# A change to a kernel

A Trainium2 kernel in raw Bass. Each change is traced through the code before it is run; then its result is given, and at the end why.

## The inputs

From the reference program:

~~~python
D_MODEL = 1024
BATCH = 1
SEQ = 1024
DEPTH = 1
CHUNK = 64
N_MEM = 256
EPS = 1e-6
GDN_HEADS = 4
GDN_DK = 128
GDN_DV = 128
CONV_K = 4
DSA_HEADS = 8
DSA_HD = 64
IDX_HEADS = 16
IDX_HD = 64
TOPK_MAX = 256
XA_HEADS = 4
XA_HD = 128
D_FF = ((8 * D_MODEL + 3 * 256 - 1) // (3 * 256)) * 256
GDN_KEY_DIM = GDN_HEADS * GDN_DK
GDN_VAL_DIM = GDN_HEADS * GDN_DV
GDN_CONV_CH = 2 * GDN_KEY_DIM + GDN_VAL_DIM
DSA_DIM = DSA_HEADS * DSA_HD
IDX_Q_DIM = IDX_HEADS * IDX_HD
IN_SPLITS = (GDN_CONV_CH, GDN_VAL_DIM, GDN_HEADS, GDN_HEADS,
             DSA_DIM, DSA_DIM, DSA_DIM, IDX_Q_DIM, IDX_HD, IDX_HEADS)
D_IN = GDN_CONV_CH + GDN_VAL_DIM + 2 * GDN_HEADS + 3 * DSA_DIM + IDX_Q_DIM + IDX_HD + IDX_HEADS
D_MIX = GDN_VAL_DIM + DSA_DIM
XA_DIM = XA_HEADS * XA_HD
kernel_name = "hybrid_gdn_dsa_memxattn_block"
_drawn_inputs = setup_inputs
def setup_inputs(seed: int = 0) -> dict:
    key = jax.random.key(seed)
    ks = jax.random.split(key, 24)
    f32 = jnp.float32
    def dense(k, fan_in, fan_out):
        return jax.random.normal(k, (DEPTH, fan_in, fan_out), f32) * fan_in ** -0.5
    def gain(k, n):
        return 1.0 + 0.02 * jax.random.normal(k, (DEPTH, n), f32)
    x = jax.random.normal(ks[0], (BATCH, SEQ, D_MODEL), f32)
    mem = jax.random.normal(ks[1], (BATCH, N_MEM, D_MODEL), f32)
    dt = jnp.exp(jax.random.uniform(ks[6], (DEPTH, GDN_HEADS), f32, np.log(1e-3), np.log(1e-1)))
    return {
        "x": x,
        "mem": mem,
        "g_mix": gain(ks[2], D_MODEL),
        "w_in": dense(ks[3], D_MODEL, D_IN),
        "conv_w": jax.random.normal(ks[4], (DEPTH, CONV_K, GDN_CONV_CH), f32) * CONV_K ** -0.5,
        "a_log": jnp.log(jax.random.uniform(ks[5], (DEPTH, GDN_HEADS), f32, 1.0, 16.0)),
        "dt_bias": dt + jnp.log(-jnp.expm1(-dt)),
        "g_gdn_out": gain(ks[7], GDN_DV),
        "g_q_dsa": gain(ks[8], DSA_HD),
        "g_k_dsa": gain(ks[9], DSA_HD),
        "w_out": dense(ks[10], D_MIX, D_MODEL),
        "g_xattn": gain(ks[11], D_MODEL),
        "g_mem": gain(ks[12], D_MODEL),
        "w_xq": dense(ks[13], D_MODEL, XA_DIM),
        "w_xkv": dense(ks[14], D_MODEL, 2 * XA_DIM),
        "g_xq": gain(ks[15], XA_HD),
        "g_xk": gain(ks[16], XA_HD),
        "w_xo": dense(ks[17], XA_DIM, D_MODEL),
        "g_ffn": gain(ks[18], D_MODEL),
        "w_gu": dense(ks[19], D_MODEL, 2 * D_FF),
        "w_down": dense(ks[20], D_FF, D_MODEL),
    }
def setup_inputs(seed=0):
    import zlib
    import numpy as np
    out = dict(_drawn_inputs(seed))
    spreads = {}
    factors = {'g_gdn_out': 6.555,
     'g_q_dsa': 8.0,
     'g_k_dsa': 8.0,
     'g_xattn': 8.0,
     'g_mem': 8.0,
     'g_xq': 8.0,
     'g_xk': 8.0,
     'g_ffn': 4.264}
    for name, (base, spread) in spreads.items():
        noise = np.random.default_rng([zlib.crc32(name.encode()), seed]).standard_normal(out[name].shape)
        drawn = base * np.exp(spread * noise) if base else spread * noise
        out[name] = __import__('jax').numpy.asarray(drawn.astype(out[name].dtype))
    for name, factor in factors.items():
        out[name] = (out[name] * factor).astype(out[name].dtype)
    return out
~~~

## The kernel

This version passes the check below. Parts that the changes do not touch are left out, as marked.

~~~python
from contextlib import ExitStack
import concourse.bass as bass
from concourse import mybir
F32 = mybir.dt.float32
F32R = mybir.dt.float32r
I32 = mybir.dt.int32
ALU = mybir.AluOpType
ACT = mybir.ActivationFunctionType
AX = mybir.AxisListType.X
P = 128
SEQ, D, N_MEM = 1024, 1024, 256
CHUNK = 64
KT = D // P
TT = SEQ // P
BANK = 512
HALVES = SEQ // BANK
EPS = 1e-6
GH, GD = 4, 128
SH, SD = 8, 64
# ... lines 20 to 28 left out
EOFF = [P * t * (t + 1) // 2 for t in range(TT + 1)]
# ... lines 30 to 33 left out
RING = 3
WHOLE = [(0, BANK), (BANK, BANK)]
# ... lines 36 to 38 left out
        self.sem, self.names, self.n = sem, list(names), 0
# ... lines 40 to 42 left out
    def mark(self, ins, name, rnd=0):
        self.n += 1
        assert self.n == self.value(name, rnd), (name, rnd, self.n)
        ins.then_inc(self.sem, 1)
        return ins
    def wait(self, eng, name, rnd=0):
        eng.wait_ge(self.sem, self.value(name, rnd))
def chunks(n):
    return [(c, min(BANK, n - c)) for c in range(0, n, BANK)]
def build_layer(nc, x, mem, g_mix, w_in, conv_w, a_log, dt_bias, g_gdn_out, g_q_dsa, g_k_dsa, w_out,
                g_xattn, g_mem, w_xq, w_xkv, g_xq, g_xk, w_xo, g_ffn, w_gu, w_down, out):
    ctx = ExitStack()
    with ctx:
# ... lines 56 to 58 left out
        def sem(name):
            return ctx.enter_context(nc.semaphore(name))
        def steps(name, names):
            return Steps(sem(name), names)
        ps = ctx.enter_context(nc.psum_tensor("ps", [P, 8, BANK], F32))
# ... lines 64 to 85 left out
        eps_t = small("eps_t", 2)
# ... lines 87 to 90 left out
        count = small("count", 8)
# ... lines 92 to 94 left out
        sd = small("sd", 128)
        rs = small("rs", 128)
# ... lines 97 to 117 left out
        WR = at("WR", [P, RING, 1024], 20)
        WS = at("WS", [P, RING, 2, 1024], 32, F32R)
        HS = at("HS", [P, 2, KT, SEQ], 56, F32R)
        X = at("X", [P, TT, D], 120)
# ... lines 122 to 130 left out
        cacc = at("cacc", [P, 2, SEQ], 195)
# ... lines 132 to 134 left out
        kdec, vb, wTt = (blk[:, :, 2 * i * BANK:2 * (i + 1) * BANK] for i in range(3))
# ... lines 136 to 141 left out
        gam = at("gam", [P, 2, BANK], 108)
        dM = at("dM", [P, BANK], 112)
        gU = at("gU", [P, BANK], 114)
        S = at("S", [P, 2, BANK], 116)
# ... lines 146 to 152 left out
        kD = at("kD", [P, 4, SEQ], 136)
        sqd = at("sqd", [P, SEQ], 186)
        sdH = at("sdH", [P, BANK], 186)
# ... lines 156 to 188 left out
        N_Z = len(units)
        units += [cols_of(w_in0, C_Z + a * P) for a in range(4)]
        units += [cols_of(w_in0, C_DQ + a * P) for a in range(12)]
        N_OUT = len(units)
# ... lines 193 to 200 left out
        ups, pairs, freed = {}, {}, []
# ... lines 202 to 215 left out
        w_split = sem("w_split")
        unit_done = sem("unit_done")
# ... lines 218 to 220 left out
        up_freed = sem("up_freed")
# ... lines 222 to 225 left out
        met = sem("met")
        meetings = [0, 0, 0]
        def meet(i, eng):
            meetings[i] += 1
            eng.drain().then_inc(met, 1)
            eng.wait_ge(met, 3 * meetings[i])
# ... lines 232 to 250 left out
        def norm_act(act, m, after=None):
# ... lines 252 to 315 left out
        def up_pe(pe, n, src, spans, ncol=P, between=None, second=None):
# ... lines 317 to 320 left out
            for half, (c, w) in enumerate(spans):
                if half and second:
                    second()
                acc = ps[0:ncol, 2 * (m % 2) + half, 0:w]
                for k in range(KT):
                    hi, lo = (WS[:, n % RING, s, k * ncol:(k + 1) * ncol] for s in (0, 1))
# ... lines 327 to 332 left out
        def up_bank(n, half):
            return ps[:, 2 * (ups[n] % 2) + half, :]
        def down_pe(pe, slots, split, blk, lhs, ready, after=None, third=None):
            for r in range(4):
                for s in range(2):
# ... lines 338 to 341 left out
                    for q in range(4):
# ... lines 343 to 349 left out
                        acc = ps[:, 4 + q, :]
# ... lines 351 to 359 left out
        def down_dve(dve, blk, first=False, after=None):
# ... lines 361 to 381 left out
        spilled = [sem("spilled0"), sem("spilled1")]
# ... lines 383 to 391 left out
        norm1 = Norm("n1", X, TT, HS, lambda e, t: e.wait_ge(x_in[t // 2], 16))
        nm_ss, nm_sd, nm_rs, nm_xn, nm_tr, nm_ev = (sem("nm_" + x) for x in ("ss", "sd", "rs", "xn", "tr", "ev"))
# ... lines 394 to 397 left out
        norm2 = Norm("n2", X, TT, HS, lambda e, t: e.wait_ge(down_add, 16 * 3 + 2 * t + 2),
                     last=TT - 2)
        norm3 = Norm("n3", X, TT, HS, lambda e, t: e.wait_ge(down_add, 16 * 5 + 2 * t + 2), last=TT - 2)
        LV = range(1, 6)
        g0p = steps("g0_pe", ["sums"] + [f"st{u}" for u in range(8)] + ["cols"])
# ... lines 403 to 414 stand in the diff
        tp = steps("gpost_pe", [f"tr{i}" for i in range(TT)])
        T_ON = 6
        td = steps("gpost_dve", ["e0", "r0"] + [f"on0{h}" for h in range(2)] + [f"y{i}" for i in range(T_ON)]
# ... lines 418 to 420 left out
        qk_in = [sem(f"qk_in{i}") for i in range(3)]
        D_UNITS = [4, 5, 6, 7, 0, 1, 2, 3]
        d0p = steps("d0_pe", [f"st{u}" for u in D_UNITS] + [f"bc{e}" for e in range(16)])
        d0a = steps("d0_act", [f"sq{u}" for u in D_UNITS] + ["sd"])
        d0d = steps("d0_dve", ["rs"] + [f"n{e}" for e in range(16)])
# ... lines 426 to 455 left out
        xu_done, xu_ev, xsq, xst, xsd, xrs = (sem("xq_" + x) for x in ("half", "evac", "sq", "sums", "sd", "rs"))
# ... lines 457 to 459 left out
        xo_, xohi, xolo = sem("xa_o"), sem("xa_ohi"), sem("xa_olo")
        f_sil, f_prod, f_hi, f_lo = sem("ff_silu"), sem("ff_prod"), sem("ff_hi"), sem("ff_lo")
        f_half = sem("ff_half")
# ... lines 463 to 480 stand in the diff
                if c < 12:
                    b, parts = c // 4 + 1, PREP[4 * (c % 4):4 * (c % 4) + 4]
                    prep(b, parts[0])
                    run(to_state, c)
                    prep(b, parts[1])
                    run(from_state, c)
                    prep(b, parts[2])
                    run(out, c)
                    prep(b, parts[3])
                else:
                    tail(2 * (c - 12))
                    run(to_state, c)
# ... lines 493 to 499 stand in the diff
            def load(n, view=None, split_at=None):
                if n >= RING:
                    sp.wait_ge(w_split, n + 1 - RING)
                slot = n % RING
# ... lines 504 to 519 left out
            for i in range(4):
                sp.dma_start(X[:, 2 * i:2 * i + 2, :], xv[:, 2 * i:2 * i + 2, :]).then_inc(x_in[i], 16)
# ... lines 522 to 529 left out
            for hh in range(2):
                rows, h = slice(CHUNK * hh, CHUNK * hh + CHUNK), slice(2 * hh, 2 * hh + 2)
                sp.dma_start(dtB[rows, :], dt_bias[0:1, h].to_broadcast([CHUNK, 2])).then_inc(row_in, 16)
                sp.dma_start(alB[rows, :], a_log[0:1, h].to_broadcast([CHUNK, 2])).then_inc(row_in, 16)
# ... lines 534 to 540 left out
            xka.wait(sp, "v1")
            sp.dma_start(kv_dram[:, :], kv0[:, :, :].rearrange("p a c -> p (a c)")).then_inc(kv_out, 16)
            for n in range(RING + 2, N_OUT + 2 * RING - 1):
                load(n)
# ... lines 545 to 555 stand in the diff
            ta.wait(sp, f"q{TT - 1}")
            sp.dma_start(gB[:, :], g_xattn[0:1, :].to_broadcast([P, D])).then_inc(gB_in, 16)
            load(N_OUT + 2 * RING - 1)
            sp.wait_ge(lg, 2 * len(duos))
            for i in (2, 3):
                sp.dma_start(X[:, 2 * i:2 * i + 2, :], xv[:, 2 * i:2 * i + 2, :]).then_inc(x_in[i], 16)
            sp.wait_ge(pvd, len(duos))
            for i in (0, 1):
                sp.dma_start(X[:, 2 * i:2 * i + 2, :], xv[:, 2 * i:2 * i + 2, :]).then_inc(x_in[i], 16)
# ... lines 565 to 573 left out
            with sp.Fori(0, FFG) as g:
                for j in range(PER):
                    slot = (N_FF + j) % RING
                    sp.wait_ge(w_split, g * PER + (N_FF + j + 1 - RING))
# ... lines 578 to 583 left out
            for t in range(TT):
                sp.wait_ge(down_add, 16 * (PAIRS_FF + FFG - 1) + 2 * t + 2)
                sp.dma_start(out[0, t * P:(t + 1) * P, :], X[:, t, :]).then_inc(out_sem, 16)
            sp.wait_ge(out_sem, 16 * TT)
        @block.gpsimd
        def _(pool):
# ... lines 590 to 606 left out
            def split(n_split, slot, land, free, cols):
# ... lines 608 to 610 left out
                hi, lo, w = WS[:, slot, 0, 0:cols], WS[:, slot, 1, 0:cols], WR[:, slot, 0:cols]
                pool.tensor_tensor(hi, w, bc(zero1[:, 0:1], [P, cols]), ALU.add).then_inc(w_hi, 1)
                pool.wait_ge(w_hi, n_split + 1)
                pool.tensor_tensor(lo, w, hi.bitcast(F32), ALU.subtract).then_inc(w_split, 1)
            def split_of(n):
                free = None
                if n >= RING:
                    kind, count = freed[n - RING]
                    free = {"up": (unit_done, count), "first": (first_done, count), "pair": (down_out, 16 * count)}[kind]
                split(n, n % RING, landed_at[n], free, KT * N_SMALL if n == 0 else 1024)
# ... lines 621 to 631 left out
            for r in (0, CHUNK):
                rows = slice(r, r + CHUNK)
# ... lines 634 to 639 left out
                    step(pool.memset(lev, 1.0))
                    select(lev, [[-2 * w, nb], [0, w]], 0, 1)
                    select(lev, [[2 * w, nb], [0, w]], w - 1, -1)
# ... lines 643 to 649 stand in the diff
            def mask_of(m):
                return bc(m.unsqueeze(1), [P, 8, CHUNK])
            def gates(b):
# ... lines 653 to 660 stand in the diff
            def level(b, s):
                gl.mark(pool.tensor_tensor(v8(gam[:, s % 2, :]), v8(Am[:, :]),
# ... lines 663 to 681 stand in the diff
                    if b < 0:
                        gates(0)
                    ga.wait(pool, "gam", b + 1)
                    gl.wait(pool, "dM", b + 1)
                    gl.mark(pool.tensor_tensor(gam[:, 0, :], gam[:, 0, :], dM[:, :], ALU.mult), "gD", b + 1)
            def decayed(c):
# ... lines 688 to 693 stand in the diff
                                            bc(last.unsqueeze(3), [P, 2, 2, P]), ALU.mult), "Sl", c)
            gdn_order(prep, lambda h: None, to_state=decayed)
            pool.wait_ge(masks_made, 1)
            split_of(N_OUT + RING - 1)
            for i, (t, a) in enumerate(duos):
                for hp in range(2):
# ... lines 700 to 702 left out
                    pool.tensor_tensor(p, p, bc(sm8[:, 16 + j % 8:17 + j % 8], [P, (t + 1) * P]), ALU.mult).then_inc(nrm, 1)
# ... lines 704 to 745 left out
        def _(pe):
# ... lines 747 to 785 left out
            xka.wait(pe, "v1")
# ... lines 787 to 818 left out
            for u in range(2, 12):
                up_pe(pe, N_QKV + u, HS, WHOLE)
                if u == 3:
                    pe.wait_ge(consts, 2)
                    g0d.wait(pe, "g")
# ... lines 824 to 830 stand in the diff
                    g0a.wait(pe, f"sq{u}")
                    for half in range(HALVES):
                        g, j = 2 * (u % 2) + half, u // 2
# ... lines 834 to 837 left out
                if 5 <= v < 13:
                    u = D_UNITS[v - 5]
                    d0a.wait(pe, f"sq{u}")
# ... lines 841 to 845 left out
                    d0p.mark(mm, f"st{u}")
                if v == 11:
                    g0a.wait(pe, "rows")
# ... lines 849 to 855 stand in the diff
                        r = slice(CHUNK * par, CHUNK * par + CHUNK)
                        mm = fn(ul, par, r)
                return mm
            def prep(b, part):
                B = b % 2
                if part == "next" and b < 3:
                    if b >= 0:
                        ga.wait(pe, "y5", b)
                    gl.wait(pe, "gU", b + 1)
                    gp.mark(pe.matmul(ps[:, 0, :], Mblk[:, :], gU[:, :], start=True, stop=True), "diff", b + 1)
                elif part == "gq":
                    if b:
                        ga.wait(pe, "w1", b - 1)
                    def gq(bank, src):
                        def fn(ul, par, r):
                            c0 = (4 * b + ul // 2) * P + par * CHUNK
                            c = slice(c0, c0 + CHUNK)
                            return pe.matmul(ps[r, bank, ul * CHUNK:(ul + 1) * CHUNK], both(4, ul % 2)[:, c],
                                             both(src, ul % 2)[:, c], start=True, stop=True)
                        return fn
                    per_unit(b, gq(2, 4))
# ... lines 877 to 891 stand in the diff
                                              ident[:, :])
                        gp.mark(mm, f"{part}{j}", b)
                elif part[0] in "yz":
# ... lines 895 to 899 left out
                    if part[0] == "y":
                        gl.wait(pe, f"X{s}", b)
                        gd.wait(pe, f"T{s - 1}", b)
                        gp.mark(tri(0, gam[:, s % 2, :], Tm[:, :]), f"y{s}", b)
                    else:
                        ga.wait(pe, f"y{s}", b)
                        if s > 1:
                            gd.wait(pe, f"TT{s - 1}", b)
                        else:
                            gl.wait(pe, "TT0", b)
                        if s < 5:
                            mm = tri(2, TTm[:, B, :], Ym[:, :])
                        else:
                            mm = tri(1, Ym[:, :], TTm[:, B, :])
                        gp.mark(mm, f"z{s}", b)
                elif part == "w":
                    gd.wait(pe, "TT5", b)
                    for ul in range(8):
                        for par in range(2):
# ... lines 919 to 922 left out
                            if ul == 7:
                                gp.mark(mm, f"w{par}", b)
            def new_v(c):
                b = c // 4
# ... lines 927 to 932 stand in the diff
                    qa_.wait(pe, "qs", c - 2)
                for ul, hl, hh, r in pairs_of(c):
                    mm = pe.matmul(ps[r, 4, hl * P:(hl + 1) * P], TTm[r, B, ul * CHUNK:(ul + 1) * CHUNK],
                                   vb[r, B, ul * P:(ul + 1) * P], start=(hl == 0), stop=(c == 0 and hl == 1),
                                   skip_group_check=True)
                if c:
                    if c % 4 == 0:
                        ga.wait(pe, "w1", b)
                    sd_.wait(pe, "S", c - 1)
                    for ul, hl, hh, r in pairs_of(c):
                        w0, h = BANK * hh + ul * CHUNK, 2 * hh + hl
# ... lines 944 to 946 left out
            def from_state(c):
                if c:
                    for ul, hl, hh, r in pairs_of(c):
                        w0, h = c * P + CHUNK * hh, 2 * hh + hl
# ... lines 951 to 954 left out
            def to_state(c):
                B = (c // 4) % 2
# ... lines 957 to 961 left out
            def out(c):
                B = (c // 4) % 2
# ... lines 964 to 970 left out
            def norm_bc(e):
                if e >= 3:
                    d0d.wait(pe, f"n{e - 3 if e < 8 else e - 2}")
# ... lines 974 to 993 left out
            def tail(h):
                if h == 0:
                    pe.wait_ge(qk_in[2], 16)
                    d0d.wait(pe, "rs")
# ... lines 998 to 1019 left out
                else:
                    norm_bc(2 * h - 1)
                    o_tr(3 * (h - 5) // 2 + 1)
# ... lines 1023 to 1029 stand in the diff
            def logits(i):
                t, a = duos[i]
                if i:
                    pe.wait_ge(Lw, 2 * i)
# ... lines 1034 to 1201 left out
        def _(act):
# ... lines 1203 to 1206 left out
            for t in range(2):
                act.activation(junk[:, t, :], M0[:, t, :], ACT.Square, accum_out=ss[:, 64 + t:65 + t]).then_inc(nm_ss, 1)
                act.wait_ge(nm_ss, t + 1)
                act.activation(sd[:, 64 + t:65 + t], ss[:, 64 + t:65 + t], ACT.Sqrt, bias=eps_t[:, 0:1],
                               scale=1.0 / D).then_inc(nm_sd, 1)
# ... lines 1212 to 1229 left out
            for half in range(HALVES):
                c = slice(half * BANK, (half + 1) * BANK)
                act.activation(wT[0:24, c], ps[64:88, half, :], ACT.Copy)
                for r in (0, SD):
                    ins = act.activation(kI[r:r + SD, 0, c], ps[0:SD, half, :], ACT.Copy)
# ... lines 1235 to 1240 left out
            def queries(a):
# ... lines 1242 to 1244 left out
                for half, (c, w) in enumerate(SCORED):
                    for j in range(2):
                        r = slice(SD * j, SD * j + SD)
                        ins = act.activation(qI[r, a % 2, j, c:c + w], up_bank(a + 1, half)[r, 0:w], ACT.Copy)
# ... lines 1249 to 1254 left out
            for hh in range(2):
                rows = slice(CHUNK * hh, CHUNK * hh + CHUNK)
                w5 = ps[rows, 5, 64:64 + 16 * 8].rearrange("p (c w) -> p c w", w=8)
                for kind in range(2):
                    w0 = 4 * kind + 2 * hh
# ... lines 1260 to 1274 left out
            def counts(h, beside):
                k, g = h // 2, h % 2
                act.wait_ge(rank_cand, max(1, h))
                for q in range(3 * g, 3 * g + 3):
# ... lines 1279 to 1282 left out
                    act.activation((beside if m % 2 else gB)[:, 0:n], score[:, EOFF[t]:EOFF[t + 1]], ACT.Sign,
                                   bias=cand[:, q:q + 1].bitcast(F32), scale=-1.0,
                                   accum_out=count[:, q:q + 1]).then_inc(rank_count, 1)
            def silu_of(u):
                act.wait_ge(conv_ev, u + 1)
                act.activation(unit_of(u), by_chunks(cacc[:, u % 2, :]), ACT.Silu).then_inc(silu_ev, 1)
            act.wait_ge(acc_out, len(entries))
            act.wait_ge(kv_out, 16)
            for u in range(12):
                n = N_QKV + u
                act.wait_ge(unit_done, ups[n] + 1)
# ... lines 1294 to 1296 left out
                act.activation(raw[:, u % 2, 3 + BANK:3 + SEQ], up_bank(n, 1), ACT.Copy).then_inc(up_freed, 1)
                if u == 1:
                    g0a.mark(act.activation(beta[:, :], wb2[:, 0:32], ACT.Sigmoid), "beta")
                    g0d.wait(act, "z")
                    g0a.mark(act.activation(gtmp[:, 32:64], gtmp[:, 0:32], ACT.Abs), "abs")
                    g0a.wait(act, "abs")
                    g0a.mark(act.activation(gtmp[:, 32:64], gtmp[:, 32:64], ACT.Exp, scale=-1.0), "exp")
                    g0a.wait(act, "exp")
                    g0a.mark(act.activation(gtmp[:, 32:64], gtmp[:, 32:64], ACT.Ln, bias=1.0), "ln")
                    g0a.mark(act.activation(alB[:, :], alB[:, :], ACT.Exp), "ea")
                if u:
                    silu_of(u - 1)
                for h in half_steps(u):
# ... lines 1310 to 1326 stand in the diff
                    else:
                        act.wait_ge(rank_count, 3 * half_steps(11)[-1] + 3)
                    g0a.mark(act.activation(sqg[:, :], QKV[:, v - 2, :], ACT.Square), f"sq{v - 2}")
                if v == 10:
# ... lines 1331 to 1333 left out
                    g0a.mark(act.activation(erem[:, :], ps[:, 5, 32:64], ACT.Exp), "erem")
                    g0a.mark(act.activation(lastb[:, :], ps[:, 5, 64:128], ACT.Exp), "last")
                if 4 <= v < 12:
# ... lines 1337 to 1354 stand in the diff
                    gp.wait(act, "diff", b + 1)
                    ga.mark(act.activation(gam[:, 0, :], ps[:, 0, :], ACT.Exp), "gam", b + 1)
                elif part[0] == "y":
                    gp.wait(act, part, b)
                    ga.mark(act.activation(Ym[:, :], ps[:, 0, :], ACT.Copy), part, b)
                elif part == "w":
                    if b >= 2:
                        sp_.wait(act, "o", 4 * (b - 1) - 1)
                    for j in range(2):
                        gp.wait(act, f"w{j}", b)
                        ga.mark(act.activation(wTt[:, B, j * BANK:(j + 1) * BANK], ps[:, 2 + j, :], ACT.Copy),
                                f"w{j}", b)
            def squares(t):
# ... lines 1368 to 1370 left out
                for k in range(4):
                    c, hl = 2 * t + k // 2, k % 2
                    ins = act.activation(gB[:, k * P:(k + 1) * P], both(0, hl)[:, c * P:(c + 1) * P], ACT.Square,
# ... lines 1374 to 1378 left out
            def values_out(t):
                act.wait_ge(v_tr, t + 1)
                act.activation(vtok[:, t, :], ps[:, 3, :], ACT.Copy).then_inc(v_ev, 1)
            def tail(h):
# ... lines 1383 to 1394 left out
            def new_v(c):
# ... lines 1396 to 1399 left out
            def from_state(c):
                if c:
                    qs_.wait(act, "qs", c - 1)
                    for hl in range(2):
# ... lines 1404 to 1410 stand in the diff
            def exp_of(i, hp):
                t = duos[i][0]
                j, n = 2 * i + hp, (t + 1) * P
# ... lines 1414 to 1417 left out
            def pt_act(i, hp):
                for m, own, c, w in pt_banks(i):
                    if own == hp and m % 2 == 0:
# ... lines 1421 to 1423 left out
                        act.activation(PT[:, i % 2, hp, c:c + w], ps[:, pt_bank(m), 0:w], ACT.Copy).then_inc(pta, 1)
            def y_of(g):
                q, a = duos[4 * g]
                act.wait_ge(pvd, 4 * g + 4)
                act.activation(yB[:, a:a + 2, :].rearrange("p a (t c) -> p a t c", c=P)[:, :, q:TT - q:TT - 1 - 2 * q, :],
                               ps[:, 6, :].rearrange("p (a t c) -> p a t c", a=2, c=P), ACT.Copy).then_inc(dyb, 1)
            def y_hi(k):
                src = yA[:, k, :] if k < 4 else yB[:, k - 4, :]
                if k == 4:
                    act.wait_ge(dyb, len(duos) // 4)
                act.activation(y_part(k, 0), src, ACT.Copy).then_inc(hs_hi, 1)
# ... lines 1435 to 1448 left out
            def xpt(j):
                for mt in range(2):
# ... lines 1451 to 1453 left out
                    act.activation(PTx[:, j % 2, mt, :], ps[:, xt_bank(j) + mt, :], ACT.Copy).then_inc(xpte, 1)
# ... lines 1455 to 1457 left out
            for j in range(8):
# ... lines 1459 to 1474 left out
                act.activation(sd[:, 32 + 4 * j:36 + 4 * j], ps[:, 7, 4 * j:4 * j + 4], ACT.Sqrt, bias=eps_t[:, 0:1],
                               scale=1.0 / GD).then_inc(xsd, 1)
# ... lines 1477 to 1481 left out
                for q in range(4):
                    act.activation(Pb[:, p, q * N_MEM:(q + 1) * N_MEM],
                                   ps[:, 2 + q // 2, (q % 2) * N_MEM:(q % 2 + 1) * N_MEM], ACT.Exp,
                                   scale=rs[:, 32 + 4 * j + q:33 + 4 * j + q], bias=sm8[:, 4 * p + q:4 * p + q + 1],
# ... lines 1486 to 1505 left out
        def _(dve):
# ... lines 1507 to 1517 left out
            for half in range(HALVES):
                dve.wait_ge(small_ev, half + 1)
                c = slice(half * BANK, (half + 1) * BANK)
                for r in (0, SD):
                    ins = dve.tensor_tensor(kI[r:r + SD, 1, c], ps[0:SD, half, :], kI[0:SD, 0, c].bitcast(F32),
                                            ALU.subtract)
            ins.then_inc(up_freed, 1)
            def queries_lo(a):
                for half, (c0, w) in enumerate(SCORED):
                    c = slice(c0, c0 + w)
                    dve.wait_ge(qi_hi, 2 * a + half + 1)
                    for j in range(2):
                        r, o = slice(SD * j, SD * j + SD), slice(SD * (1 - j), SD * (2 - j))
                        ins = dve.tensor_tensor(qI[o, a % 2, j, c], up_bank(a + 1, half)[r, 0:w],
# ... lines 1532 to 1545 left out
            for e, (a, j, t, c, w) in enumerate(entries):
                if e % PER_A == 0 and a + 1 < 8:
                    queries_lo(a + 1)
                acc = score[:, EOFF[t] + c:EOFF[t] + c + w]
# ... lines 1550 to 1595 left out
            def mask(t, stage):
                n, q = (t + 1) * P, RANKED.index(t)
                s = score[:, EOFF[t]:EOFF[t + 1]]
                V, room, tie, order = kth[:, q:q + 1], count[:, q:q + 1], tieW[:, 0:n], orderW[:, 0:n]
# ... lines 1600 to 1609 left out
                    rlink(dve.scalar_tensor_tensor(tie, order, room, tie, ALU.is_le, ALU.mult))
                elif stage == "out":
                    rlink(dve.scalar_tensor_tensor(tie, s, V, tie, ALU.is_le, ALU.subtract))
                else:
# ... lines 1614 to 1639 stand in the diff
                dve.wait_ge(up_freed, ups[N_QKV + u] + 1)
                if u >= 2:
                    dve.wait_ge(silu_ev, u - 1)
                y, r = cacc[:, u % 2, :], raw[:, u % 2, :]
                clink(dve.tensor_scalar(y, r[:, 0:SEQ], tap(u, 0), None, ALU.mult))
                for k in range(1, 4):
                    ins = dve.scalar_tensor_tensor(y, r[:, k:k + SEQ], tap(u, k), y, ALU.mult, ALU.add)
                    if k < 3:
                        clink(ins)
                ins.then_inc(conv_ev, 1)
                if u == 0:
                    g0d.mark(dve.tensor_tensor(by_head(gtmp), by_head(wb2, 32), bc(dtB[:, :].unsqueeze(1), [P, 16, 2]), ALU.add), "z")
                    g0d.wait(dve, "z")
                    g0d.mark(dve.tensor_scalar(gtmp[:, 64:96], gtmp[:, 0:32], 0.0, None, ALU.max), "max")
                    g0d.wait(dve, "max")
                    g0a.wait(dve, "ln")
                    g0d.mark(dve.tensor_tensor(gtmp[:, 64:96], gtmp[:, 64:96], gtmp[:, 32:64], ALU.add), "sp")
                    g0d.wait(dve, "sp")
                    g0a.wait(dve, "ea")
# ... lines 1659 to 1662 left out
            def columns():
# ... lines 1664 to 1667 left out
                g0d.wait(dve, "ek")
                g0d.mark(dve.reciprocal(rk2[:, :], ek[:, :]), "rk2")
                g0d.mark(dve.tensor_scalar(of_q, sums[:, :, :, 0:2], EPS * GD, EPS * EPS * GD, ALU.mult, ALU.add), "eq")
                g0d.wait(dve, "rk2")
                g0d.mark(dve.tensor_tensor(bk2[:, :], rk2[:, :], beta[:, :], ALU.mult), "bk2")
                g0a.wait(dve, "last")
                g0d.mark(dve.tensor_scalar(ned[:, :], gtmp[:, 96:128], -1.0, None, ALU.mult), "ned")
                g0d.wait(dve, "bk2")
# ... lines 1676 to 1679 left out
            for v in range(Z_SLOTS):
                if v == 12:
                    columns()
                for h in half_steps(12 + v):
# ... lines 1684 to 1709 stand in the diff
                    gd.mark(dve.transpose(Tm[:, :], TTm[:, B, :]), "T0", b)
                elif part == "v":
                    if b == 0:
                        g0a.wait(dve, "bk")
# ... lines 1714 to 1720 stand in the diff
                    gp.wait(dve, f"z{s}", b)
                    if s < 5:
                        gd.wait(dve, f"T{s - 1}", b)
                        gd.mark(dve.tensor_tensor(Tm[:, :], Tm[:, :], ps[:, 2, :], ALU.subtract), f"T{s}", b)
                        gd.wait(dve, f"T{s}", b)
                        gd.mark(dve.transpose(TTm[:, B, :], Tm[:, :]), f"TT{s}", b)
                    else:
                        gd.wait(dve, f"TT{s - 1}", b)
                        gd.mark(dve.tensor_tensor(TTm[:, B, :], TTm[:, B, :], ps[:, 1, :], ALU.subtract), f"TT{s}", b)
            def out(c):
# ... lines 1731 to 1733 left out
                if c:
                    qa_.wait(dve, "qs", c - 1)
                    ins = dve.tensor_tensor(o, o, v, ALU.add)
                else:
                    ins = dve.tensor_copy(o, v)
                sd_.mark(ins, "ot", c)
            def to_state(c):
# ... lines 1741 to 1745 left out
                    sd_.mark(dve.tensor_tensor(new, Sl[:, :].rearrange("p (a c) -> p a c", a=2), kv, ALU.add), "S", c)
                else:
                    sd_.mark(dve.tensor_copy(new, kv), "S", c)
# ... lines 1749 to 1752 left out
            def inverse_o(i, t0, t1):
                ta.wait(dve, f"sd{i}")
# ... lines 1755 to 1765 left out
            def head_norm(e):
                u, src, half = half_unit(e)
# ... lines 1768 to 1770 left out
            def tail(h):
# ... lines 1772 to 1943 left out
~~~

## The check

Each version is built for the chip and then run in the instruction-level simulator with its race detector on. The run must end, and the outputs must be finite and agree with the reference within bounds. A version can fail by a data race, a semaphore race, a deadlock, NaN or inf, wrong values, a read of memory that it has not written, or a refusal by the build. The simulator fills memory that was never written with NaN and refuses most reads of bytes that still belong to an earlier tile. The race detector takes semaphore waits and drains, with what follows from them, as order. Queue order serves between TensorE's matmuls and transposes, except in the row-tile case below; on another engine it does not order a compute instruction's write after an earlier compute instruction's read, whatever the distance. It also counts as data races, when nothing orders them, two engines on one PSUM bank and 32-partition quadrant, reads included; two matmuls from different row tiles of one tiling mode into one bank and quadrant; and two Pool instructions in which different Q7 cores both read or both write the same 16 partitions, the cores being counted from each operand's start partition. A wait on an engine's compute instruction covers its earlier compute instructions. Most reads of SBUF or PSUM bytes last written under another tensor's name are refused, padding included.

## Change 1, to the kernel above

~~~diff
--- before.py
+++ after.py
@@ -403,12 +403,13 @@
         g0a = steps("g0_act", ["beta", "abs", "exp", "ln", "ea"] + [f"sq{u}" for u in range(8)]
                     + ["rows", "ed", "erem", "last", "bk"])
         g0d = steps("g0_dve", ["z", "max", "sp", "g", "ek", "rk2", "eq", "bk2", "ned", "ked"])
-        gp = steps("gdn_pe", ["diff", "GQ", "k0", "k1", "v0", "v1"]
-                   + [f"{x}{s}" for s in LV for x in "yz"] + ["w0", "w1"])
-        gd = steps("gdn_dve", ["A", "Q", "nk0", "kd0", "nk1", "kd1", "T0", "vb0", "vb1"]
-                   + [f"{x}{s}" for s in LV for x in (("T", "TT") if s < 5 else ("TT",))])
+        gp = steps("gdn_pe", ["diff", "GQ"] + [f"{x}{s}" for s in (1, 2, 3) for x in "yz"]
+                   + ["k0", "k1", "y4", "z4", "v0", "v1", "y5", "z5", "w0", "w1"])
+        gd = steps("gdn_dve", ["A", "Q", "T0"] + [f"{x}{s}" for s in (1, 2, 3) for x in ("T", "TT")]
+                   + ["nk0", "kd0", "nk1", "kd1", "T4", "TT4", "vb0", "vb1", "TT5"])
+        hs_done = sem("x_slices_done")
         ga = steps("gdn_act", ["gam"] + [f"y{s}" for s in LV] + ["w0", "w1"])
-        gl = steps("gdn_pool", ["gU", "dM", "gD", "X0", "X1", "TT0"] + [f"X{s}" for s in LV if s > 1])
+        gl = steps("gdn_pool", ["gU", "dM", "gD", "X0", "TT0", "X1"] + [f"X{s}" for s in LV if s > 1])
         sp_, sd_ = steps("scan_pe", ["v", "s", "o"]), steps("scan_dve", ["S", "ot"])
         sa_, sl_ = steps("scan_act", ["vn"]), steps("scan_pool", ["Sl"])
         qs_, qa_ = steps("scan_qs_pe", ["qs"]), steps("scan_qs_act", ["qs"])
@@ -463,18 +464,22 @@
         out_sem = sem("out_stored")
         def bc(ap, shape):
             return ap.to_broadcast(shape)
-        PREP = ["gq", "k", "x0", "v"] + [f"{x}{s}" for s in LV for x in "yz"] + ["w", "next"]
+        PREP = (["gq", "x0"] + [f"{x}{s}" for s in (1, 2, 3) for x in "yz"]
+                + ["k", "y4", "z4", "v", "y5", "z5", "w", "next"])
+        LAST2 = (N_Z + 14, N_Z + 15)
         def half_unit(e):
             u, half = e // 2, e % 2
             return u, (kD if u < 4 else qD)[:, u % 4, half * BANK:(half + 1) * BANK], half
         def bc_bank(e):
             return e % 3 if e < 8 else e % 2
-        def gdn_order(prep, tail, new_v=None, from_state=None, to_state=None, out=None):
+        def gdn_order(prep, tail, new_v=None, from_state=None, to_state=None, out=None, beside=None):
             def run(step, c):
                 if step:
                     step(c)
+            run(beside, "diff")
             prep(-1, "next")
             for part in PREP:
+                run(beside, part)
                 prep(0, part)
             for c in range(SEQ // CHUNK):
                 run(new_v, c)
@@ -493,7 +498,6 @@
                     run(from_state, c)
                     run(out, c)
                     tail(2 * (c - 12) + 1)
-        MEET_MIX = 1
         block = ctx.enter_context(nc.Block())
         @block.sync
         def _(sp):
@@ -545,11 +549,12 @@
             sp.wait_ge(kv_out, 16)
             for s in spilled:
                 sp.wait_ge(s, 16 * 8)
-            sp.wait_ge(met, 3 * MEET_MIX)
+            d0d.wait(sp, "rs")
             back = d_dram.rearrange("(i u) p c -> i p u c", u=4)
             sp.dma_start(vraw[:, :, :], back[2]).then_inc(qk_in[2], 16)
+            gp.wait(sp, "k1", 3)
+            sp.dma_start(kD[:, :, :], back[1]).then_inc(qk_in[1], 16)
             gp.wait(sp, "v1", 3)
-            sp.dma_start(kD[:, :, :], back[1]).then_inc(qk_in[1], 16)
             sp.dma_start(zS[:, :, :], z_dram.rearrange("u p c -> p u c")).then_inc(z_in, 16)
             gp.wait(sp, "w1", 3)
             sp.dma_start(qD[:, :, :], back[0]).then_inc(qk_in[0], 16)
@@ -643,7 +648,7 @@
             step(pool.iota(negdist[:, :], pattern=[[-1, SEQ]], base=SEQ - P, channel_multiplier=1,
                            allow_small_or_imprecise_dtypes=True))
             pool.drain().then_inc(consts, 1)
-            for n in range(RING, N_OUT + RING - 1):
+            for n in range(RING, N_OUT + 1):
                 split_of(n)
             def v8(ap):
                 return ap.rearrange("p (u c) -> p u c", c=CHUNK)
@@ -653,8 +658,8 @@
                 if b:
                     gp.wait(pool, "diff", b - 1)
                 else:
-                    pool.wait_ge(met, 3 * MEET_MIX)
                     g0d.wait(pool, "bk2")
+                    pool.wait_ge(hs_done, 1)
                 for dst, by, name in ((gU, gdec, "gU"), (dM, bk2, "dM")):
                     gl.mark(pool.tensor_tensor(v8(dst[:, :]), bc(by[:, 8 * b:8 * b + 8].unsqueeze(2), [P, 8, CHUNK]),
                                                mask_of(Us[:, :]), ALU.mult), name, b)
@@ -663,19 +668,23 @@
                                            mask_of(Lev[:, s * CHUNK:(s + 1) * CHUNK]), ALU.mult), f"X{s}", b)
             def prep(b, part):
                 B = b % 2
-                if part == "k":
+                if part == "gq":
                     gd.wait(pool, "A", b)
+                    if b == 0:
+                        pool.wait_ge(hs_done, 4)
                     gl.mark(pool.tensor_tensor(v8(Xm[:, :]), v8(Am[:, :]), mask_of(Lev[:, 0:CHUNK]), ALU.mult), "X0", b)
                 elif part == "x0":
-                    level(b, 1)
                     gl.wait(pool, "X0", b)
                     gl.mark(pool.tensor_tensor(v8(TTm[:, B, :]), mask_of(I64[:, :]), v8(Xm[:, :]), ALU.subtract), "TT0", b)
-                elif part == "v":
+                    level(b, 1)
+                elif part == "y1":
                     gd.wait(pool, "Q", b)
                     level(b, 2)
                 elif part in ("z1", "z2", "z3"):
                     gp.wait(pool, f"y{part[1]}", b)
                     level(b, int(part[1]) + 2)
+                    if b == 0 and part == "z3":
+                        split_of(N_OUT + 1)
                 elif part == "z5" and b < 3:
                     gates(b + 1)
                 elif part == "next" and b < 3:
@@ -688,6 +697,9 @@
                 if c + 1 == SEQ // CHUNK:
                     return
                 last = lastb[:, :].rearrange("p (a k) -> p a k", a=2)[:, :, 2 * (c + 1):2 * (c + 1) + 2]
+                if c == 0:
+                    for s in spilled:
+                        pool.wait_ge(s, 16 * 8)
                 sd_.wait(pool, "S", c)
                 sl_.mark(pool.tensor_tensor(Sl[:, :].rearrange("p (a l c) -> p a l c", a=2, l=2),
                                             S[:, (c + 1) % 2, :].rearrange("p (a l c) -> p a l c", a=2, l=2),
@@ -824,7 +836,7 @@
                     for i, lhs in enumerate((Ublk[:, :], Mblk[:, :], half_ones[:, 0:P], half_ones[:, P:2 * P])):
                         mm = pe.matmul(ps[:, 5, 32 * i:32 * i + 32], lhs, gdec[:, :], start=True, stop=True)
                     g0p.mark(mm, "sums")
-            for v in range(16):
+            for v in range(14):
                 up_pe(pe, N_Z + v, HS, WHOLE)
                 if 3 <= v < 11:
                     u = v - 3
@@ -849,7 +861,42 @@
                     for k in range(4):
                         mm = pe.transpose(ps[:, 6, k * P:(k + 1) * P], sqg[:, k * P:(k + 1) * P], ident[:, :])
                     g0p.mark(mm, "cols")
-            meet(0, pe)
+            def last_two(k, first, ready=None):
+                for i in first:
+                    n = LAST2[i]
+                    if k == 6:
+                        pe.wait_ge(w_split, n + 1)
+                    for half, (c, w) in enumerate(WHOLE):
+                        if ready:
+                            ready[i][half]()
+                        acc = ps[:, 4 + 2 * i + half, 0:w]
+                        hi, lo = (WS[:, n % RING, s, k * P:(k + 1) * P] for s in (0, 1))
+                        pe.matmul(acc, lo, HS[:, 0, k, c:c + w], start=(k == 6), stop=False)
+                        pe.matmul(acc, hi, HS[:, 1, k, c:c + w], start=False, stop=False)
+                        mm = pe.matmul(acc, hi, HS[:, 0, k, c:c + w], start=False, stop=(k == 7))
+                    if k == 7:
+                        mm.then_inc(unit_done, 1)
+                    elif i == 1 and k >= 3:
+                        mm.then_inc(hs_done, 1)
+            def beside(part):
+                if part == "diff":
+                    last_two(6, (0, 1), ((lambda: g0a.wait(pe, "rows"), lambda: g0a.wait(pe, "last")),
+                                         (lambda: g0d.wait(pe, "eq"), lambda: d0a.wait(pe, "sd"))))
+                    last_two(5, (0, 1))
+                    pe.wait_ge(up_freed, ups[N_Z + 13] + 1)
+                elif part == "x0":
+                    for k in (4, 3, 2):
+                        last_two(k, (0, 1))
+                elif part == "z1":
+                    last_two(1, (0,))
+                elif part == "y2":
+                    last_two(1, (1,))
+                elif part == "z2":
+                    last_two(0, (0,))
+                elif part == "y3":
+                    last_two(0, (1,))
+                elif part == "z3":
+                    last_two(7, (0, 1))
             def per_unit(b, fn):
                 for ul in range(8):
                     for par in range(2):
@@ -877,15 +924,13 @@
                     gp.mark(per_unit(b, gq(3, 0)), "GQ", b)
                 elif part in ("k", "v"):
                     for j in range(2):
-                        if part == "k":
-                            bank, src = j, 4
-                            if j == 0:
-                                ga.wait(pe, "gam", b)
-                            elif b:
-                                gd.wait(pe, "TT5", b - 1)
-                        else:
-                            bank, src = 3 - 2 * j, 8
-                            gd.wait(pe, ("Q", "kd1")[j], b)
+                        bank, src = 1 + 2 * j, 4 if part == "k" else 8
+                        if part == "v":
+                            gd.wait(pe, f"kd{j}", b)
+                        elif j:
+                            gd.wait(pe, "Q", b)
+                        elif b:
+                            gd.wait(pe, "TT5", b - 1)
                         for q in range(4):
                             c, hl = 4 * b + 2 * j + q // 2, q % 2
                             mm = pe.transpose(ps[:, bank, q * P:(q + 1) * P], both(src, hl)[:, c * P:(c + 1) * P],
@@ -927,6 +972,8 @@
                 B = b % 2
                 if c % 4 == 0:
                     gd.wait(pe, "TT5", b)
+                if c == 0:
+                    pe.wait_ge(up_freed, ups[LAST2[1]] + 1)
                 if c:
                     sa_.wait(pe, "vn", c - 1)
                 if c > 1:
@@ -1023,7 +1070,7 @@
                     norm_bc(2 * h)
                     norm_bc(2 * h + 1)
                     o_tr(3 * (h - 5) // 2 + 2)
-            gdn_order(prep, tail, new_v, from_state, to_state, out)
+            gdn_order(prep, tail, new_v, from_state, to_state, out, beside)
             for t in range(T_ON, TT):
                 o_tr(t)
             meet(0, pe)
@@ -1310,17 +1357,19 @@
                     counts(h, sqg)
             silu_of(11)
             act.wait_ge(silu_ev, 12)
-            for v in range(16):
+            def spill(v):
                 n = N_Z + v
                 act.wait_ge(unit_done, ups[n] + 1)
                 if v >= 2:
                     act.wait_ge(spilled[v % 2], 16 * (v // 2))
                 for half in range(HALVES):
-                    ins = act.activation(cacc[:, v % 2, half * BANK:(half + 1) * BANK], up_bank(n, half),
-                                         ACT.Silu if v < 4 else ACT.Copy)
+                    src = up_bank(n, half) if v < 14 else ps[:, 4 + 2 * (v - 14) + half, :]
+                    ins = act.activation(cacc[:, v % 2, half * BANK:(half + 1) * BANK], src, ACT.Silu if v < 4 else ACT.Copy)
                 ins.then_inc(up_freed, 1)
                 act.wait_ge(up_freed, ups[n] + 1)
                 act.dma_start(z_dram[v] if v < 4 else d_dram[v - 4], cacc[:, v % 2, :]).then_inc(spilled[v % 2], 16)
+            for v in range(14):
+                spill(v)
                 if 2 <= v < 10:
                     if v > 2:
                         g0p.wait(act, f"st{v - 3}")
@@ -1337,18 +1386,18 @@
                     if v > 4:
                         d0p.wait(act, f"st{D_UNITS[v - 5]}")
                     d0a.mark(act.activation(sqd[:, :], cacc[:, v % 2, :], ACT.Square), f"sq{D_UNITS[v - 4]}")
-                if v == 13:
-                    d0p.wait(act, "st3")
-                    d0a.mark(act.activation(sdH[:, :], ps[:, 7, :], ACT.Sqrt, bias=eps_t[:, 0:1], scale=1.0 / SD), "sd")
                 if v == 12:
                     g0d.wait(act, "ek")
                     g0a.mark(act.activation(bk[:, :], ek[:, :], ACT.Sqrt), "bk")
+                    d0p.wait(act, "st3")
+                    d0a.mark(act.activation(sdH[:, :], ps[:, 7, :], ACT.Sqrt, bias=eps_t[:, 0:1], scale=1.0 / SD), "sd")
                 if v < Z_SLOTS:
                     for h in half_steps(12 + v):
                         counts(h, rankA)
-            for s in spilled:
-                act.wait_ge(s, 16 * 8)
-            meet(1, act)
+            def beside(part):
+                if part == "k":
+                    spill(14)
+                    spill(15)
             def prep(b, part):
                 B = b % 2
                 if part == "next" and b < 3:
@@ -1404,7 +1453,7 @@
                         ins = act.activation(both(0, hl)[:, c * P:(c + 1) * P], ps[:, 4, 2 * P + hl * P:2 * P + (hl + 1) * P],
                                              ACT.Copy, scale=gtmp[:, 96 + 2 * c + hl:97 + 2 * c + hl])
                     qa_.mark(ins, "qs", c - 1)
-            gdn_order(prep, tail, new_v=new_v, from_state=from_state)
+            gdn_order(prep, tail, new_v=new_v, from_state=from_state, beside=beside)
             squares(TT - 1)
             o_rms(1, T_ON, TT)
             meet(1, act)
@@ -1614,26 +1663,27 @@
                     rlink(dve.scalar_tensor_tensor(s, tie, -BIG, negdist[:, (TT - 1 - t) * P:SEQ], ALU.mult, ALU.add))
             def bias_only(t):
                 rlink(dve.tensor_copy(score[:, EOFF[t]:EOFF[t + 1]], negdist[:, (TT - 1 - t) * P:SEQ]))
-            MASKS = {8: [(2, "count"), (2, "tie")], 10: [(2, 0), (2, 1)], 12: [(2, "kept"), (2, "out"), (2, "bias")],
-                     14: [(3, "count"), (3, "tie")], 15: [(3, 0), (3, 1)],
-                     18: [(3, "kept"), (3, "out")], 20: [(3, "bias"), (4, "count")], 22: [(4, "tie"), (4, 0)],
-                     24: [(4, 1)], 26: [(4, 2), (4, "kept")], 28: [(4, "out"), (4, "bias")],
+            MASKS = {15: [(2, "count"), (2, "tie")], 16: [(2, 0), (2, 1)], 17: [(2, "kept"), (2, "out")],
+                     18: [(2, "bias"), (3, "count")], 19: [(3, "tie"), (3, 0)], 20: [(3, 1)], 21: [(3, "kept")],
+                     22: [(3, "out"), (3, "bias")], 23: [(4, "count")], 24: [(4, "tie"), (4, 0)], 25: [(4, 1)],
+                     26: [(4, 2), (4, "kept")], 28: [(4, "out"), (4, "bias")],
                      30: [(5, "count"), (5, "tie")], 31: [(5, 0), (5, 1)],
                      34: [(5, 2)], 36: [(5, "kept")], 38: [(5, "out"), (5, "bias")], 40: [(6, "count")],
                      42: [(6, "tie")], 44: [(6, 0)], 46: [(6, 1)], 47: [(6, 2), (6, 3)],
                      50: [(6, "kept"), (6, "out")], 52: [(6, "bias"), (7, "count")], 54: [(7, "tie"), (7, 0)],
                      56: [(7, 1)], 58: [(7, 2)], 60: [(7, 3)], 62: [(7, "kept")], 63: [(7, "out"), (7, "bias")]}
             def threshold(p):
-                if p == 2:
+                if p == 10:
+                    dve.wait_ge(unit_done, ups[LAST2[1]] + 1)
                     kth_flushed()
                     above(7)
-                elif p == 4:
+                elif p == 11:
                     for t in (2, 3, 6):
                         above(t)
-                elif p == 6:
+                elif p == 13:
                     above(5)
                     above(4)
-                elif p == 8:
+                elif p == 14:
                     kth_settled()
             dve.wait_ge(cols_sb, 1)
             for u in range(12):
@@ -1684,26 +1734,28 @@
                     rank(h)
             d0a.wait(dve, "sd")
             d0d.mark(dve.reciprocal(rsH[:, :], sdH[:, :]), "rs")
-            meet(2, dve)
             def v4(t, c0=0):
                 return t[:, c0:c0 + 4 * P].rearrange("p (h c) -> p h c", c=P)
             def v8(ap):
                 return ap.rearrange("p (u c) -> p u c", c=CHUNK)
             def prep(b, part):
                 B = b % 2
-                if part == "k":
+                if part == "gq":
                     if b >= 2:
                         sp_.wait(dve, "o", 4 * (b - 1) - 1)
                     gp.wait(dve, "GQ", b)
                     gl.wait(dve, "gD", b)
+                    if b == 0:
+                        dve.wait_ge(hs_done, 4)
                     gd.mark(dve.tensor_tensor(Am[:, :], ps[:, 2, :], gam[:, 0, :], ALU.mult), "A", b)
                     gd.mark(dve.tensor_tensor(QKm[:, B, :], ps[:, 3, :], gam[:, 0, :], ALU.mult), "Q", b)
+                elif part == "k":
                     for tl in range(2):
                         sc = slice(8 * b + 4 * tl, 8 * b + 4 * tl + 4)
                         gp.wait(dve, f"k{tl}", b)
                         for dst, by, name in ((nkbd[:, tl * BANK:(tl + 1) * BANK], ned, "nk"),
                                               (kdec[:, B, tl * BANK:(tl + 1) * BANK], ked, "kd")):
-                            gd.mark(dve.tensor_tensor(v4(dst), v4(ps[:, tl, :]), bc(by[:, sc].unsqueeze(2), [P, 4, P]),
+                            gd.mark(dve.tensor_tensor(v4(dst), v4(ps[:, 1 + 2 * tl, :]), bc(by[:, sc].unsqueeze(2), [P, 4, P]),
                                                       ALU.mult), f"{name}{tl}", b)
                 elif part == "x0":
                     gl.wait(dve, "TT0", b)
@@ -1714,7 +1766,7 @@
                     for tl in range(2):
                         sc = slice(8 * b + 4 * tl, 8 * b + 4 * tl + 4)
                         gp.wait(dve, f"v{tl}", b)
-                        gd.mark(dve.tensor_tensor(v4(vb[:, B, tl * BANK:(tl + 1) * BANK]), v4(ps[:, 3 - 2 * tl, :]),
+                        gd.mark(dve.tensor_tensor(v4(vb[:, B, tl * BANK:(tl + 1) * BANK]), v4(ps[:, 1 + 2 * tl, :]),
                                                   bc(bk[:, sc].unsqueeze(2), [P, 4, P]), ALU.mult), f"vb{tl}", b)
                 elif part[0] == "z":
                     s = int(part[1])
~~~

### Trace

1. The diff, in order.
- `gp`, `gd` and `gl` are reordered, and the semaphore `hs_done` is new.
- `PREP` is reordered; `LAST2` and a `beside` hook are added; `MEET_MIX` goes.
- SP: `met` is replaced by `d0d` "rs"; `kD` waits for k1 round 3, `zS` for v1.
- Pool: splits up to N_OUT come early and N_OUT+1 comes at z3. `gates(0)` waits `hs_done` 1 and X0 waits 4. Levels move, and `Sl` waits for `spilled`.
- PE: units 14 and 15 of the z group run in slices into banks 4 to 7. The "k" and "v" transposes go to banks 1 and 3. `new_v(0)` waits for `up_freed`.
- ACT: `spill` becomes a function, its last two calls come at "k", and "sd" moves to v=12.
- DVE: mask and threshold slots move, A/Q move to "gq", nk/kd stay at "k", and vb reads banks 1 and 3.

2. Do the mark orders match the code? New `PREP` is gq, x0, y1 z1 y2 z2 y3 z3, k, y4 z4, v, y5 z5, w, next: 16 parts, so four slices of four still cover it.
- PE marks diff, GQ, y1 to z3, k0 k1, y4 z4, v0 v1, y5 z5, w0 w1, as in `gp`.
- DVE marks A Q, T0, T1 to TT3, nk0 kd0 nk1 kd1, T4 TT4, vb0 vb1, TT5, as in `gd`.
- Pool marks gU dM gD, X0, TT0, X1, then X2 to X5, as in `gl`. The assert in `mark` holds.

3. Do gU, dM and gam overwrite HS too early? HS starts at 56 KiB; its low slice k lies at 88+4k. gU and dM, at 112 to 116, are low slice 6. `last_two(6, (0, 1))` marks `hs_done` on i=1, after both units have read it, and `gates(0)` waits for 1. gam, at 108 to 112, is low slice 5. "diff" is issued after `last_two(5, ...)`, matmuls complete in order by the Trainium skill's TensorE page, and ACT waits for "diff". S, at 116, is slice 7; PE reads it at z3, before the scan's first product. All three close.

4. Does `hs_done` reach 4? Increments come only for i=1 and k = 6, 5, 4, 3, one engine in order: 1, 2, 3, 4. PE issues k=4, 3, 2 at the x0 hook with no wait, so DVE's and Pool's wait at "gq" is met. No deadlock there.

5. Are banks 4 to 7 free when the two units start? The first matmuls wait for "rows" (bank 4), "last" (bank 5), "eq" (bank 6) and "sd" (bank 7), each the last printed reader. "sd" at v=12 waits for "st3". PE issues it in its own v=12 trip after ACT's "sq3" at v=11, so there is no cycle. Banks 0 to 3 are covered by the wait on `ups[N_Z + 13] + 1`, and `new_v(0)` waits for unit 15's evacuation before it writes bank 4.

6. Can the ring of weights lock up? `split_of(N_OUT)` needs N_Z+13 done, which precedes the hook. `split_of(N_OUT + 1)` needs N_Z+14 done; Pool asks for it at z3 after waiting only for y3, and PE finishes slice 7 at its z3 hook without Pool's help. SP's load of N_OUT+4 needs `w_split` N_OUT+2, which follows that split. Later SP waits for both `spilled` semaphores at 128; ACT's `spill(14)` and `spill(15)` at "k" supply the last stores. It advances.

7. Are k's banks clean? k0 writes bank 1: for b>0 it waits for TT5 of b-1, that bank's last DVE reader; for b=0 the unit 13 wait serves. k1 writes bank 3 after "Q", which read it. v0 waits for kd0 and v1 for kd1, so the transposes into banks 1 and 3 follow DVE's reads of k. This much is ordered.

8. Who writes banks 1 and 3 after v? DVE's "v" part waits for `v0` and reads `ps[:, 1, :]` into vb, marks "vb0", then reads bank 3 and marks "vb1". The next writer of bank 3 is "w", which waits for "TT5", after vb1 in `gd`. The next writer of bank 1 is z5: `mm = tri(1, Ym[:, :], TTm[:, B, :])`. Is it held until vb0 has finished reading?

9. Round b=0, PE in order: v0, v1, y5, z5. y5 waits for `gl` X5 and `gd` T4. z5 waits for `ga` y5 and, since s=5 > 1, `gd` TT4. With 19 `gd` marks a round, counted from list order, T4 is the 14th, TT4 the 15th, vb0 the 16th, vb1 the 17th and TT5 the 18th or last; the exact list is settled next. Either way TT4 stands before vb0, so its value is reached with the vb0 read not begun.

10. Correction to the count: A, Q, T0 make 3; T1 to TT3 make 9; nk0 to kd1 make 13; T4 is 14, TT4 15, vb0 16, vb1 17, TT5 18. The round has 18 marks. The wait of z5 is for 15 at b=0 while vb0 is 16.

11. Does another path order vb0 before z5? ACT's y5 waits only for `gp` y5 and reads bank 0. Pool's X5 was made at z3 after `gp` y3 and cannot depend on vb0. v1 waits for kd1, the 13th mark. None depends on vb0. Lines 895 to 899, which open the y/z branch and hold `s` and `tri`, are left out. In the old order v1 used bank 1 and vb1 was marked before T1, so TT4 covered the reader of bank 1 and no separate wait was needed. The new list moves vb0 behind TT4 and that cover is lost.

12. Both sides touch all four quadrants of bank 1: vb0 reads [P, 512], z5 writes both 64-partition halves. The Trainium skill's PSUM page says a TensorE write and a VectorE read on one bank and quadrant collide, and the bank is not arbitrated. The same bytes are also overwritten, so vb could take z5's product. z5 of each later round has the same gap: chunks interleave there, but `new_v` and `to_state` sit before v or after z5 in other slices, and b=0 has nothing between.

13. Remaining places. `kD` at 136 is loaded after k1 of round 3; QKV's base is in left-out lines, so its overlap is undecided. The `Sl` write is preceded by the `spilled` waits. The masks keep the same stage sequence for groups 2, 3 and 4, and threshold 14 precedes the first mask at 15.

14. Weighing: the order lists, ring and HS slices hold on the printed lines. The unguarded pair is DVE's vb0 read of bank 1 against PE's z5 write of it, missing in every schedule and met in the first prep round. The forecast is a data race, with the left-out five lines as the only doubt.

Verdict before the run: it fails with a data race (chance of passing: 13 in 100).

### Result

The version failed with a data race.

~~~text
PsumBankConflict: PSUM bank conflict (core 0): DVE READ(ps) and the earlier PE WRITE(ps) both use PSUM bank 1, partitions 0-31, and nothing orders them: the earlier instruction is PE instruction #2553 and engine DVE is only synchronized with PE instructions through #2518.
Prior Instruction I-4044 :  PE Matmult out=[dt.float32@ps_set+960:[[4096, 64], [1, 64]]] in=[dt.float32@blk_108_set+3520:[[8192, 64], [1, 64]], dt.float32@Ym_112_set+448:[[512, 64], [1, 64]]] start_tensor_calc=True stop_tensor_calc=True tile_size=(64, 64) tile_position=(0, 0) 
Current Instruction I-11734 : DVE TensorTensor wait:S[gdn_pe]>=13 out=[dt.float32@blk_108_set+1024:[[8192, 128], [1, 512]]] in=[dt.float32@ps_set+512:[[4096, 128], [1, 512]], dt.float32@bk_79_set:[[32, 128], [1, 4], [0, 128]]] op=AluOpType.mult  update:S[gdn_dve]++1
~~~

## Trying a fix

Steps 8 to 12 found it. The DVE read waits for `gdn_pe` 13, which is "v0", and is "vb0", mark 16. The PE write at `ps` +960 is z5's last unit in bank 1, held only for "TT4", mark 15. A wait for "vb0" is missing.

~~~diff
--- before.py
+++ after.py
@@ -956,4 +956,5 @@
                             mm = tri(2, TTm[:, B, :], Ym[:, :])
                         else:
+                            gd.wait(pe, "vb0", b)
                             mm = tri(1, Ym[:, :], TTm[:, B, :])
                         gp.mark(mm, f"z{s}", b)
~~~

The wait puts z5's write of bank 1 after DVE's read in every round. DVE reaches "vb0" from "v0", which PE issues earlier, so no cycle appears. Bank 3 is already held by "TT5", bank 2 by the earlier TT marks, and no mark count changes. The remaining risk is a second fault in the later scan or in overlays whose bases are left out, such as the buffer of `vraw`. Chance of passing: 85 in 100.

The patched version passed the check.

The pass confirms that this wait orders z5's write of bank 1 after the "vb0" read; the patched version was not run on a chip. The patch cures the fault and keeps the change. The cause's "held only for "TT4"" is false: `ga.wait(pe, f"y{s}", b)` holds z5 too, though it does not cover the read.

## Why change 1 failed

The deciding rule, in both the check and the Trainium skill's PSUM page, is that two engines on one bank and quadrant must be ordered. Before the change bank 1 held v1 and "vb1" stood before "T1", so z5's wait for "TT4" covered the read. The page says that a chip raises `PSUM_COLLISION` when such accesses overlap. Even without overlap, a z5 that finishes first replaces the values that vb0 needs.

The trace in hindsight. The forecast before the run was right, and steps 8, 10 and 11 decided it. Step 9's "With 19 `gd` marks a round" is false: there are 18, as step 10 recounts. Step 12's "`new_v` and `to_state` sit before v or after z5 in other slices" is false. In later rounds "v" ends one chunk's slot, and the next runs `new_v`, y5, `to_state`, z5, so both stand between them. Whether their waits cover vb0 rests partly on left-out lines, so the gap claimed for later rounds is unproven. Steps 5 and 13 also lean on left-out lines, for the readers of banks 4 to 7 and the place of QKV. The message bears out step 11 in that the left-out opening of the y/z branch holds no wait that covers vb0. The pass of the patched version clears the ring, the HS slices and the `kD` load for the check.

To carry over. When a change reorders steps that share a counting semaphore or swaps their PSUM banks, recheck for each bank's next writer that its wait value still lies at or after the mark of the last reader, or that another path orders the two.
